# A change to a kernel

A Trainium2 kernel in raw Bass. Each change is traced through the code before it is run; then its result is given, and at the end why.

## The inputs

From the reference program:

~~~python
D_MODEL = 1024
BATCH = 1
SEQ = 1024
DEPTH = 1
CHUNK = 64
Q_BLOCK = 128
PLE_DIM = 256
DEEPNORM_ALPHA = (2 * DEPTH) ** 0.25
DEEPNORM_BETA = (8 * DEPTH) ** -0.25
LN_EPS = 1e-5
RMS_EPS = 1e-6
MIX_WIDTH = D_MODEL
HEAD_DIM = 64
POOL_WIDTH = MIX_WIDTH // 4
POOL_GROUPS = 4
POOL_GROUP_DIM = POOL_WIDTH // POOL_GROUPS
POOL_WINDOWS = (2, 4, 8, 16)
SSD_WIDTH = 3 * MIX_WIDTH // 8
SSD_HEADS = SSD_WIDTH // HEAD_DIM
SSD_GROUPS = 2
SSD_STATE = 128
SSD_CONV = 4
SSD_XBC_WIDTH = SSD_WIDTH + 2 * SSD_GROUPS * SSD_STATE
SB_WIDTH = MIX_WIDTH - POOL_WIDTH - SSD_WIDTH
SB_HEADS = SB_WIDTH // HEAD_DIM
COL_POOL = 0
COL_Z = COL_POOL + POOL_WIDTH
COL_XBC = COL_Z + SSD_WIDTH
COL_DT = COL_XBC + SSD_XBC_WIDTH
COL_Q = COL_DT + SSD_HEADS
COL_K = COL_Q + SB_WIDTH
COL_V = COL_K + SB_WIDTH
IN_COLS = COL_V + SB_WIDTH
D_FF = ((8 * D_MODEL // 3 + 255) // 256) * 256
FFN_CONV = 3
kernel_name = 'hybrid_pool_ssd_stickbreak_deepnorm_trunk'
_drawn_inputs = setup_inputs
def setup_inputs(seed: int = 0) -> dict:
    key = jax.random.key(seed)
    ks = jax.random.split(key, 26)
    def nrm(k, shape, scale):
        return jax.random.normal(k, shape, jnp.float32) * scale
    dt0 = jnp.exp(jax.random.uniform(ks[6], (DEPTH, SSD_HEADS), jnp.float32, np.log(1e-3), np.log(1e-1)))
    return {
        'x': nrm(ks[0], (BATCH, SEQ, D_MODEL), 1.0),
        'p': nrm(ks[1], (DEPTH, BATCH, SEQ, PLE_DIM), 1.0),
        'w_in': nrm(ks[2], (DEPTH, D_MODEL, IN_COLS), D_MODEL ** -0.5),
        'pool_w': nrm(ks[3], (DEPTH, POOL_GROUPS, POOL_GROUP_DIM, POOL_GROUP_DIM), POOL_GROUP_DIM ** -0.5),
        'pool_scale': 1.0 + nrm(ks[4], (DEPTH, POOL_WIDTH), 0.1),
        'ssd_conv_w': nrm(ks[5], (DEPTH, SSD_CONV, SSD_XBC_WIDTH), SSD_CONV ** -0.5),
        'ssd_conv_b': nrm(ks[7], (DEPTH, SSD_XBC_WIDTH), 0.01),
        'ssd_dt_bias': dt0 + jnp.log(-jnp.expm1(-dt0)),
        'ssd_a_log': jnp.log(jax.random.uniform(ks[8], (DEPTH, SSD_HEADS), jnp.float32, 1.0, 16.0)),
        'ssd_d': 1.0 + nrm(ks[9], (DEPTH, SSD_HEADS), 0.1),
        'ssd_norm_w': 1.0 + nrm(ks[10], (DEPTH, SSD_WIDTH), 0.05),
        'w_out': nrm(ks[11], (DEPTH, MIX_WIDTH, D_MODEL), MIX_WIDTH ** -0.5 * DEEPNORM_BETA),
        'ln1_g': 1.0 + nrm(ks[12], (DEPTH, D_MODEL), 0.05),
        'ln1_b': nrm(ks[13], (DEPTH, D_MODEL), 0.01),
        'ffn_w_up': nrm(ks[14], (DEPTH, D_MODEL, 2 * D_FF), D_MODEL ** -0.5),
        'ffn_conv_w': nrm(ks[15], (DEPTH, FFN_CONV, 2 * D_FF), FFN_CONV ** -0.5),
        'ffn_conv_b': nrm(ks[16], (DEPTH, 2 * D_FF), 0.01),
        'ffn_w_down': nrm(ks[17], (DEPTH, D_FF, D_MODEL), D_FF ** -0.5 * DEEPNORM_BETA),
        'ln2_g': 1.0 + nrm(ks[18], (DEPTH, D_MODEL), 0.05),
        'ln2_b': nrm(ks[19], (DEPTH, D_MODEL), 0.01),
        'ple_w_gate': nrm(ks[20], (DEPTH, D_MODEL, D_MODEL), D_MODEL ** -0.5),
        'ple_w_proj': nrm(ks[21], (DEPTH, PLE_DIM, D_MODEL), PLE_DIM ** -0.5 * DEEPNORM_BETA),
    }
def setup_inputs(seed=0):
    import zlib
    import numpy as np
    out = dict(_drawn_inputs(seed))
    spreads = {}
    factors = {'pool_scale': 2.836,
     'ssd_conv_b': 8.0,
     'ssd_d': 2.94,
     'ssd_norm_w': 3.986,
     'ln1_b': 5.434,
     'ffn_conv_b': 8.0,
     'ln2_b': 5.693}
    for name, (base, spread) in spreads.items():
        noise = np.random.default_rng([zlib.crc32(name.encode()), seed]).standard_normal(out[name].shape)
        drawn = base * np.exp(spread * noise) if base else spread * noise
        out[name] = __import__('jax').numpy.asarray(drawn.astype(out[name].dtype))
    for name, factor in factors.items():
        out[name] = (out[name] * factor).astype(out[name].dtype)
    return out
~~~

## The kernel

This version passes the check below. Parts that the changes do not touch are left out, as marked.

~~~python
from contextlib import ExitStack
import numpy as np
import concourse.bass as bass
from concourse import mybir
F32 = mybir.dt.float32
F32R = mybir.dt.float32r
I32 = mybir.dt.int32
SIGN = -2 ** 31
ALU = mybir.AluOpType
ACT = mybir.ActivationFunctionType
P = 128
D = 1024
S = 1024
HALF = 512
KT = D // P
MT = S // P
HEAD = 64
POOL_W = 256
SSD_W = 384
SSD_HEADS = 6
STATE = 128
CONV = 4
# ... lines 23 to 31 left out
SCALE = HEAD ** -0.5
PAIRS = 3
BIG = 3.0e38
NEG = -3.0e4
COL_Z = POOL_W
COL_XBC = COL_Z + SSD_W
COL_DT = COL_XBC + SSD_W + 4 * STATE
COL_Q = COL_DT + SSD_HEADS
# ... lines 40 to 46 stand in the diff
           "C": COL_XBC + SSD_W + 2 * STATE, "z": COL_Z, "p": 0}
TURNED = ["v0", "v1", "v2", "dt"]
UNITS = [("in", 0), ("in", 1)] + [("x", i) for i in range(KT)] + [("in", i) for i in range(2, len(IN_TILES))]
OUT_ORDER = [5, 6, 7, 0, 1, 3, 2, 4]
# ... lines 51 to 57 left out
UNIT = {u: n for n, u in enumerate(UNITS)}
RAWS = 2
RINGS = 3
RING_OF = {}
# ... lines 62 to 79 stand in the diff
    return n if n < UNIT[("x", 0)] else n - KT
def projection_plan():
    p = 0
    pro = []
# ... lines 84 to 90 left out
    by_step = []
    for g, window in enumerate(WINDOWS):
        pieces = []
        for i, name in enumerate(window):
# ... lines 95 to 114 stand in the diff
                used += cost[i]
                i += 1
            by_step.append(now)
        assert i == len(pieces)
    return pro, by_step
PROLOGUE, BY_STEP = projection_plan()
PLACE = {}
for _it in PROLOGUE + [x[0] for s in BY_STEP for x in s]:
    PLACE[(_it[1], _it[2]) if _it[0] != "turn" else ("turn%d" % _it[1], _it[2])] = _it[3]
DONE_AT = [[it for it, part, parts in s if part == parts - 1] for s in BY_STEP]
# ... lines 125 to 129 left out
SPLIT_AT = {}
for _r in range(5, len(IN_TILES)):
    SPLIT_AT.setdefault(STARTS[_r - 2] + 1, []).append(_r)
def evacuated_at(*names):
    return 1 + max(s for s, d in enumerate(DONE_AT) for it in d if it[:2] in names)
# ... lines 135 to 148 stand in the diff
def task_place(name):
    pairs = [t % 4 if t < TAIL else 2 + (t - TAIL) % 2 for t in range(len(TASKS))]
    t = TASKS.index(name)
    return pairs[t], pairs[:t].count(pairs[t])
# ... lines 153 to 159 left out
def build(nc, ctx, a, out):
    kb = 1024
    top = [2 * kb]
    def put(name, shape, dt=F32, at=None):
        size = -(-4 * int(np.prod(shape[1:])) // 32) * 32
        if at is None:
            at = top[0]
            top[0] += size
        assert at + size <= 229368, (name, at, size)
        return nc.alloc_sbuf_tensor_at(name, shape, dt, offset=at)
    def sem(name):
        return ctx.enter_context(nc.semaphore(name))
    raw = put("raw", [P, RAWS, D])
# ... lines 173 to 180 stand in the diff
    st = put("ln_stats", [P, MT, 16])
    x0 = top[0]
    xh = put("x_hi", [P, KT, S], F32R)
    xl = put("x_lo", [P, KT, S], F32R)
    mh = put("mix_hi", [P, KT, S], F32R, x0)
# ... lines 186 to 191 left out
    def over(name, shape, first, dt=F32, of=0):
        assert first + (4 * int(np.prod(shape[1:])) + of * kb) / (4 * kb) <= 28, name
        return put(name, shape, dt, slot0 + (4 * first + of) * kb)
    stage = over("x_stage", [P, KT, S], 0)
    ht = over("h_tiles", [P, len(H_TILES), S], 1)
    sets = [13, 7]
    qh = [over("q_hi%d" % i, [P, S], sets[i], F32R) for i in range(2)]
# ... lines 199 to 212 stand in the diff
    hs = over("states", [P, MT, SSD_W], 15)
    cb = over("cb", [P, 2, S], 18)
    wt = [over("decayed%d" % i, [P, 2, S], (20, 25)[i]) for i in range(2)]
    ce = [over("c_scaled%d" % i, [P, 2, S], (22, 13)[i]) for i in range(2)]
# ... lines 217 to 236 left out
    h2h = over("last_h_hi", [P, PER_CHUNK, S], 15, F32R)
    h2l = over("last_h_lo", [P, PER_CHUNK, S], 17, F32R)
    last_w = [[over("last_w%d%d" % (i, j), [P, D], s_, F32R) for j, s_ in enumerate(at)]
              for i, at in enumerate(((10, 23), (19, 20)))]
# ... lines 241 to 253 stand in the diff
    split_done = sem("split_done")
# ... lines 255 to 264 stand in the diff
    dt_v = sem("dt_v")
    dt_a = sem("dt_a")
    tap_done, conv_done, silu_done = sem("tap_done"), sem("conv_done"), sem("silu_done")
# ... lines 268 to 298 left out
    def wait_evacuated(eng, p):
        eng.wait_ge(p_free[p % 2], p // 2 + 1)
    def bank_of(p):
        return ps[:, p if p < 4 else p % 2, :]
    def unit_place(n, lo):
        kind, i = UNITS[n]
# ... lines 305 to 315 left out
    def wait_ring_free(eng, n, it=0):
        if n not in RING_OF or RING_OF[n] < RINGS:
            return
        kind, i = UNITS[BY_RING[RING_OF[n] - RINGS]]
        if kind == "in":
            eng.wait_ge(p_full, PLACE[(IN_TILES[i], 1)] + 1)
# ... lines 322 to 329 left out
    def hi(n, it=0):
# ... lines 331 to 335 left out
        nc.scalar.activation(unit_place(n, False), unit_raw(n), ACT.Copy).then_inc(hi_done, 1)
    def lo(n, it=0, eng=nc.vector):
# ... lines 338 to 346 left out
    def _(eng):
# ... lines 348 to 380 left out
        with eng.Fori(0, CHUNKS - 2) as it:
            for j in range(6):
# ... lines 383 to 385 left out
                src = a["u_up"][i + 4 * it] if kind == "up" else a["u_down"][i + 2 * it]
                eng.dma_start(raw[:, n % RAWS, :], src).then_inc(raw_in[n % RAWS], 16)
# ... lines 388 to 398 left out
    def _(eng):
        mm = nc.tensor.matmul
        def three(dst, w_hi, w_lo, x_hi, x_lo, first, last):
            mm(dst, w_hi, x_hi, start=first, stop=False)
            mm(dst, w_hi, x_lo, start=False, stop=False)
            return mm(dst, w_lo, x_hi, start=False, stop=last)
        def piece(it, part, parts):
            kind, name, h, p = it
            bank = bank_of(p)
            if part == 0 and p >= 4:
                wait_evacuated(eng, p - 2 if p >= 6 else p - 4)
            if kind == "tile":
# ... lines 411 to 415 left out
                for kt in range(part * KT // parts, (part + 1) * KT // parts):
                    c = slice(kt * P, (kt + 1) * P)
                    s_ = slice(h * HALF, (h + 1) * HALF)
                    if name == "dt":
                        mm(bank, wh[:, slot, c], xh[:, kt, s_], start=kt == 0, stop=False)
                        last = mm(bank, wh[:, slot, c], xl[:, kt, s_], start=False, stop=kt == KT - 1)
                    else:
                        last = three(bank, wh[:, slot, c], wl[:, slot, c], xh[:, kt, s_], xl[:, kt, s_],
                                     kt == 0, kt == KT - 1)
# ... lines 425 to 432 stand in the diff
                mm(bank[:, 0:DTN], table("tri_le"), sm[:, 5, :], start=True, stop=True)
                last = mm(bank[:, 64:64 + DTN], table("ones"), sm[:, 5, :], start=True, stop=True)
# ... lines 435 to 481 stand in the diff
            for kind, name, h, p in PROLOGUE[:4]:
                s_ = slice(h * HALF, (h + 1) * HALF)
                i = IN_TILES.index(name)
                last = three(bank_of(p), wh[:, i, c], wl[:, i, c], xh[:, kt, s_], xl[:, kt, s_],
                             kt == 0, kt == KT - 1)
                if kt == KT - 1:
                    last.then_inc(p_full, 1)
# ... lines 489 to 505 stand in the diff
            if before and name[:2] == "sp":
                eng.wait_ge(var_done, 1)
            elif before:
                eng.wait_ge(d_free[pair], before)
            return two(pair)
        def turn(dst, src):
            return nc.tensor.transpose(dst, src, table("ident"))
        def evacuated(name):
            pair, before = task_place(name)
            eng.wait_ge(d_free[pair], before + 1)
        def out_rows(m, kts):
# ... lines 517 to 521 left out
            for kt in kts:
# ... lines 523 to 525 left out
                elif kt < 5:
                    eng.wait_ge(ssd_split, (3, 2, 4).index(kt) + 1)
# ... lines 528 to 532 left out
        for name in TASKS:
# ... lines 534 to 558 left out
            dst = bank_pair(name)
# ... lines 560 to 628 left out
        def column_tile(item, slot, n, it=0, halves=(0, 1)):
# ... lines 630 to 672 left out
        def up(t, n, it=0):
# ... lines 674 to 690 left out
        def down(n, d, it=0):
            eng.wait_ge(split_done, n + 2 + 6 * it)
            eng.wait_ge(h_done, d // 8 + 2 + 2 * it)
            for k in range(16):
# ... lines 695 to 697 left out
                s_, c = slice(h * HALF, (h + 1) * HALF), slice(j * P, (j + 1) * P)
# ... lines 699 to 703 left out
        def last_down(n, d):
            def part(k, i):
                s_, c = slice(k // 8 * HALF, (k // 8 + 1) * HALF), slice(k % 8 * P, (k % 8 + 1) * P)
# ... lines 707 to 718 left out
            for k in range(16):
# ... lines 720 to 728 left out
                part(k, 3).then_inc(dn_full, 1)
# ... lines 730 to 732 left out
        def chunk(c, n, it=0):
# ... lines 734 to 747 left out
    def _(eng):
        act = nc.scalar.activation
        def evacuate(it):
            kind, name, h, p = it
            if kind == "sums" or (kind == "turn" and name == 3):
                return
            eng.wait_ge(p_full, p + 1)
# ... lines 755 to 782 stand in the diff
        hi(UNIT[("in", 3)])
# ... lines 784 to 808 stand in the diff
            if n in CONV_AT:
                j = CONV_AT.index(n)
                for hh_ in range(2):
                    wait_evacuated(eng, PLACE[(H_TILES[j], hh_)])
                if j:
                    eng.wait_ge(conv_done, j)
                act(cv[:, j, :], ht[:, j, :], ACT.Identity, scale=param("conv_w", 4 * j + 3),
                    bias=param("conv_b", j)).then_inc(tap_done, 1)
            if n == DT_AT + 1:
                eng.wait_ge(dt_v, 1)
                act(sm[:, 2, :], sm[:, 1, :], ACT.Exp).then_inc(dt_a, 1)
                eng.wait_ge(dt_a, 1)
                act(sm[:, 2, :], sm[:, 2, :], ACT.Ln, bias=1.0)
                act(sm[:, 4, :], param("a_log", 0, DTN), ACT.Exp).then_inc(dt_a, 1)
            if n == SUMS_AT:
# ... lines 824 to 835 stand in the diff
        meet(eng, 1)
        def task(name):
            eng.wait_ge(d_full, TASKS.index(name) + 1)
            pair = task_place(name)[0]
# ... lines 840 to 842 left out
        for g in range(2):
            src, free = task("bt%d" % g)
            act(bn[:, g, :, :].rearrange("p m n -> p (m n)"), src, ACT.Copy).then_inc(free, 1)
# ... lines 846 to 849 left out
        for g in range(2):
            src, free = task("cb%d" % g)
            act(cb[:, g, :], src, ACT.Copy).then_inc(free, 1)
        def exponents(h):
            eng.wait_ge(arg_done, h + 1)
            if h >= 4:
                eng.wait_ge(d_full, TASKS.index("yy0") + 1)
            elif h >= 2:
                eng.wait_ge(sb_split, 3)
                eng.wait_ge(d_full, TASKS.index("st3") + 1)
            act(wt[h // 2 % 2][:, h % 2, :], tmp[:, :], ACT.Exp).then_inc(wexp_done, 1)
            src, free = task("cu%d" % h)
            act(ce[h // 2 % 2][:, h % 2, :], src, ACT.Exp).then_inc(free, 1)
# ... lines 863 to 878 left out
        eng.wait_ge(d_full, TASKS.index("yy1") + 1)
        hi(UNIT[("out", 5)])
        hi(UNIT[("out", 6)])
        for k in range(2):
            src, free = task("po%d" % k)
            act(mh[:, k, :], src, ACT.Copy, scale=param("pool_scale", k)).then_inc(mixh, 1)
# ... lines 885 to 892 left out
        for k, unit in enumerate(OUT_ORDER[5:]):
# ... lines 894 to 896 left out
            act(mh[:, 2 + i, :], cv[:, i, :], ACT.Copy).then_inc(mixh, 1)
        def gain_bias(m):
            eng.wait_ge(t_full, m + 1)
            for kt in range(KT):
                last = act(acc[:, kt, m * P:(m + 1) * P], two(2 + m % 2)[:, kt * P:(kt + 1) * P], ACT.Identity,
                           scale=param("ln1_g", kt), bias=param("ln1_b", kt))
# ... lines 903 to 925 left out
        def tap(c, t, it=0):
# ... lines 927 to 935 left out
        def gate(c, i, it=0):
# ... lines 937 to 948 left out
        def chunk(c, n, it=0):
# ... lines 950 to 977 left out
        for h in range(2):
            eng.wait_ge(*((half_full, 1) if h == 0 else (u_full, LAST_UP + 1)))
            s_ = slice(h * HALF, (h + 1) * HALF)
            act(cf[:, 1, s_], two(LAST_UP % 2)[:, s_], ACT.Identity, scale=param("ff_w", 3 * (4 * c + 3) + 2),
                bias=param("ff_b", 4 * c + 3)).then_inc(half_tap, 1)
        for m in range(MT):
# ... lines 984 to 988 left out
            act(on[:, m % 4, :], two(m % 2), ACT.Identity, scale=st[:, m, 13:14],
                bias=st[:, m, 12:13]).then_inc(o_nrm, 1)
    @block.vector
    def _(eng):
        v = nc.vector
        chained = [0]
        def link(ins):
            chained[0] += 1
            ins.then_inc(dve_chain, 1)
            eng.wait_ge(dve_chain, chained[0])
        def evacuate(it):
            kind, name, h, p = it
            if kind == "sums":
                eng.wait_ge(p_full, p + 1)
                v.tensor_copy(sm[:, 6:8, :], ps[:, p % 2, 0:128].rearrange("p (k n) -> p k n", k=2)[:, :, 0:DTN]
                              ).then_inc(p_free[p % 2], 1)
                wait_evacuated(eng, p)
                v.tensor_tensor(sm[:, 8, :], sm[:, 7, :], sm[:, 6, :], ALU.subtract).then_inc(decay_done, 1)
            elif kind == "turn" and name == 3:
                eng.wait_ge(p_full, p + 1)
                f = slice(4 * h * SSD_HEADS, 4 * (h + 1) * SSD_HEADS)
                by_tile = lambda ap: ap.rearrange("p (m n) -> p m n", m=4)
                src = by_tile(ps[:, p % 2, :])
                link(v.tensor_tensor(by_tile(sm[:, 0, f]), src[:, :, 0:SSD_HEADS],
# ... lines 1013 to 1021 stand in the diff
        def split_dt(n):
            eng.wait_ge(hi_done, n + 1)
            second = lambda ap: ap.rearrange("p (k c) -> p k c", k=KT)[:, :, HEAD:HEAD + SSD_HEADS]
# ... lines 1025 to 1030 stand in the diff
        for it in PROLOGUE[:4]:
            evacuate(it)
        lo(UNIT[("in", 3)])
# ... lines 1034 to 1067 stand in the diff
                    split_dt(UNIT[("in", r)])
                else:
                    lo(UNIT[("in", r)])
            for j, at in enumerate(TAPS_AT):
                if n in at:
# ... lines 1073 to 1075 left out
                    ins = v.scalar_tensor_tensor(out=cv[:, j, b:], in0=ht[:, j, :S - b],
# ... lines 1077 to 1080 left out
                    else:
                        ins.then_inc(conv_done, 1)
            if n == DT_AT:
                wait_evacuated(eng, PLACE[("turn3", 1)])
                v.tensor_scalar(sm[:, 1, :].bitcast(I32), sm[:, 0, :].bitcast(I32), SIGN, None,
                                ALU.bitwise_or).then_inc(dt_v, 1)
            if n == DT_AT + 2:
# ... lines 1088 to 1090 left out
                v.scalar_tensor_tensor(out=sm[:, 5, :], in0=sm[:, 3, :], scalar=-1.0, in1=sm[:, 4, :],
                                       op0=ALU.mult, op1=ALU.mult).then_inc(dt_v, 1)
        meet(eng, 1)
        def task(name):
            eng.wait_ge(d_full, TASKS.index(name) + 1)
            pair = task_place(name)[0]
            return two(pair), d_free[pair]
        def evacuated(name):
            pair, before = task_place(name)
            eng.wait_ge(d_free[pair], before + 1)
        eng.wait_ge(dt_a, 4)
        for k in range(4):
            src, free = task("xt%d" % k)
            for c in range(2):
                ch = 2 * k + c
                ins = v.tensor_tensor(heads(xdt[:, ch, :]), heads(src[:, c * HALF:c * HALF + SSD_W]),
                                      per_head(3, ch), ALU.mult)
                (ins.then_inc(free, 1) if c else ins.then_inc(xdt_done, 1))
        def argument(h):
            src, _ = task("cu%d" % h)
            if h:
                eng.wait_ge(wexp_done, h)
            for c in range(MT):
                t = slice(c * P, (c + 1) * P)
                ins = v.scalar_tensor_tensor(out=tmp[:, t], in0=src[:, t],
                                             scalar=sm[:, 6, c * SSD_HEADS + h:c * SSD_HEADS + h + 1],
                                             in1=table("cap_le"), op0=ALU.subtract, op1=ALU.min)
            ins.then_inc(arg_done, 1)
        def decayed(h):
# ... lines 1120 to 1124 left out
            v.tensor_tensor(c_, c_, cv[:, 5 + g, :], ALU.mult).then_inc(wt_done, 1)
        def gated(i):
            src, free = task("yy%d" % i)
            eng.wait_ge(silu_done, 10)
            v.scalar_tensor_tensor(out=cv[:, i, :], in0=cv[:, i, :], scalar=param("ssd_d", i), in1=src,
                                   op0=ALU.mult, op1=ALU.add).then_inc(free, 1)
            evacuated("yy%d" % i)
            v.tensor_tensor(cv[:, i, :], cv[:, i, :], ht[:, 7 + i, :], ALU.mult).then_inc(hg_done, 1)
        for g in range(PAIRS):
            v.tensor_copy(mh[:, 5 + g, :], sb[:, g, :]).then_inc(mixh, 1)
        for k in range(4):
            src, free = task("st%d" % k)
            for c in range(2 if k < 3 else 1):
# ... lines 1138 to 1141 left out
                ins = v.tensor_tensor(hs[:, ch + 1, :], hs[:, ch + 1, :], src[:, c * HALF:c * HALF + SSD_W], ALU.add)
# ... lines 1143 to 1180 left out
        src, free = task("rm0")
# ... lines 1182 to 1244 left out
        def conv(c, t, it=0):
# ... lines 1246 to 1254 left out
        def product(c, i, it=0):
# ... lines 1256 to 1266 left out
        def add_down(c, it=0, by_half=False, ks=range(16)):
# ... lines 1268 to 1286 left out
        def chunk(c, n, it=0):
# ... lines 1288 to 1336 left out
        for m in range(MT):
# ... lines 1338 to 1345 left out
            v.scalar_tensor_tensor(out=st[:, m, 12:13], in0=st[:, m, 12:13], scalar=-1.0, in1=st[:, m, 13:14],
                                   op0=ALU.mult, op1=ALU.mult).then_inc(o_aff, 1)
# ... lines 1348 to 1350 left out
        v.tensor_tensor(on[:, m % 4, :], on[:, m % 4, :], lnb[:, :], ALU.add).then_inc(o_last, 1)
    @block.gpsimd
    def _(eng):
        g = nc.gpsimd
        chained = [0]
        def link(ins):
            chained[0] += 1
            ins.then_inc(pool_chain, 1)
            eng.wait_ge(pool_chain, chained[0])
        def doubled(dst, src, k, rows, done=None):
            link(g.tensor_copy(dst[rows, :k], src[rows, :k]))
            ins = g.tensor_tensor(dst[rows, k:], src[rows, k:], src[rows, :S - k], ALU.add)
            if done is None:
                link(ins)
            else:
                ins.then_inc(done, 1)
# ... lines 1367 to 1370 left out
        for ch in range(MT):
            if ch % 2:
                pair, before = task_place("xt%d" % (ch // 2))
                eng.wait_ge(d_free[pair], before + 1)
            else:
                eng.wait_ge(xdt_done, ch // 2 + 1)
            g.tensor_tensor(heads(xw[:, ch, :]), heads(xdt[:, ch, :]), per_head(8, ch),
                            ALU.mult).then_inc(xw_done, 1)
        every, upper = slice(0, P), slice(HEAD, P)
        def mean_and_rest(i):
            eng.wait_ge(pool_scaled, i + 1)
            link(g.tensor_tensor(pb[:, 0:16], pb[:, 0:16], table("pool_cnt")[:, 16 * i:16 * i + 16], ALU.mult))
            g.tensor_tensor(ht[:, 10 + i, :], pb[:, :], ht[:, 10 + i, :], ALU.subtract).then_inc(pooled, 1)
# ... lines 1384 to 1387 left out
        for k in range(PAIRS):
            eng.wait_ge(mixh, k + 1)
            g.tensor_tensor(ml[:, 5 + k, :], sb[:, k, :], mh[:, 5 + k, :].bitcast(F32),
                            ALU.subtract).then_inc(sb_split, 1)
# ... lines 1392 to 1400 left out
        for m in range(MT - 1):
            if m in GAIN_ON_VECTOR:
                eng.wait_ge(o_gain, GAIN_ON_VECTOR.index(m) + 1)
# ... lines 1404 to 1406 left out
            g.tensor_tensor(on[:, m % 4, :], on[:, m % 4, :], lnb[:, :], ALU.add).then_inc(o_bias, 1)
# ... lines 1408 to 1410 left out
def _tables():
    i, j = np.arange(P)[:, None], np.arange(P)[None, :]
    one = lambda c: np.broadcast_to(c, (P, P)).astype(np.float32)
    cnt = np.ones((P, P), np.float32)
    for tile in range(2):
# ... lines 1416 to 1424 stand in the diff
def _columns(v):
    return v.reshape(-1, P).T
def kernel(**inputs):
# ... lines 1428 to 1471 left out
~~~

## The check

Each version is built for the chip and then run in the instruction-level simulator with its race detector on. The run must end, and the outputs must be finite and agree with the reference within bounds. A version can fail by a data race, a semaphore race, a deadlock, NaN or inf, wrong values, a read of memory that it has not written, or a refusal by the build. The simulator fills memory that was never written with NaN and refuses most reads of bytes that still belong to an earlier tile.

## Change 1, to the kernel above

~~~diff
--- before.py
+++ after.py
@@ -40,7 +40,7 @@
 COL_K = COL_Q + 384
 COL_V = COL_K + 384
 H_TILES = ["x0", "x1", "x2", "B0", "B1", "C0", "C1", "z0", "z1", "z2", "p0", "p1"]
-WINDOWS = [["v1", "q1", "k1", "x0", "x1", "x2"], ["v2", "q2", "k2", "B0", "B1", "C0"],
+WINDOWS = [["x0", "v1", "q1", "k1", "x1", "x2"], ["B0", "v2", "q2", "k2", "B1", "C0"],
            ["dt", "C1", "z0", "z1", "z2", "p0", "p1"]]
 IN_TILES = ["v0", "q0", "k0"] + [t for w in WINDOWS for t in w]
 IN_COLS = {"q": COL_Q, "k": COL_K, "v": COL_V, "x": COL_XBC, "B": COL_XBC + SSD_W,
@@ -62,18 +62,21 @@
 for _n, _u in enumerate(UNITS):
     if _u[0] in ("in", "gate", "up", "down") and _n < len(UNITS) - 2:
         RING_OF[_n] = len(RING_OF)
-TABLES = ["ident", "ones", "tri_le", "mask_lt", "cap_lt", "cap_le", "neg_ge", "neg_lt",
+TABLES = ["ident", "ones", "tri_le", "cap_le", "cap_gt",
           "pool_cnt", "rms_0", "rms_1", "rms_2", "from_first", "from_last"]
-STEPS = [(g, qh, kb, hd) for g in range(PAIRS) for qh in range(2)
-         for kb in range(4 * qh + 3, -1, -1) for hd in range(2)]
-NSTEP = len(STEPS)
-PER_PAIR = NSTEP // PAIRS
-def first_col(n):
-    _, qh, kb, _ = STEPS[n]
-    return max(0, P * kb - HALF * qh)
-def on_diagonal(n):
-    _, qh, kb, _ = STEPS[n]
-    return kb >= 4 * qh
+Z_TICKS = (0, 3, 6, 14, 17, 23, 25, 29)
+BLOCK_TICK = {3: 6, 2: 17, 1: 25, 0: 31}
+PER_PAIR = 30
+NTICK = PAIRS * PER_PAIR
+Z_AT = {PER_PAIR * g + t: MT * g + i for g in range(PAIRS) for i, t in enumerate(Z_TICKS)}
+AV_TASKS = [(g, k, kb) for g in range(PAIRS) for k in (3, 2, 1, 0) for kb in range(2 * k + 1, -1, -1)]
+TASK_AT = {PER_PAIR * g + BLOCK_TICK[k] + 2 * k + 1 - kb: i for i, (g, k, kb) in enumerate(AV_TASKS)}
+TASKS_A_PAIR = len(AV_TASKS) // PAIRS
+LAG = 4
+def z_block(n):
+    return n // MT, MT - 1 - n % MT
+def weight_column(b):
+    return {7: 0, 6: 2048, 5: 3840, 4: 0, 3: 1280, 2: 2304, 1: 3072, 0: 3584}[b]
 def ple_item(kind, j):
     return (2 * j if j > 1 else j) + (0 if kind == "gate" else 1 if j > 1 else 2)
 def raw_place(n):
@@ -95,20 +98,22 @@
             for h in range(2):
                 it = ("tile", name, h, p)
                 p += 1
-                pieces += [(it, 0, 2), (it, 1, 2)]
+                pieces += [(it, part, 4) for part in range(4)]
             if name == "z2":
                 pieces.append((("sums", "sums", 0, p), 0, 1))
                 p += 1
-            if (name[0] == "q" and i == 1) or (name == "C1" and g == 2):
+            if (name[0] == "q" and i == 2) or (name == "C1" and g == 2):
                 for hh in range(2):
                     pieces.append((("turn", g + 1, hh, p), 0, 1))
                     p += 1
-        cost = [1 if it[0] == "sums" else 2 if it[0] == "turn" else 8 if it[1] == "dt" else 12
+        cost = [1 if it[0] == "sums" else 2 if it[0] == "turn" else 4 if it[1] == "dt" else 6
                 for it, _, _ in pieces]
+        share = [8 if PER_PAIR * g + s in TASK_AT or s in (3, 4, 5, 14) else 5 for s in range(PER_PAIR)]
         used, i = 0, 0
         for s in range(PER_PAIR):
             now = []
-            while i < len(pieces) and (used + cost[i] / 2 <= (s + 1) * sum(cost) / PER_PAIR or s == PER_PAIR - 1):
+            while i < len(pieces) and (used + cost[i] / 2 <= sum(share[:s + 1]) * sum(cost) / sum(share)
+                                       or s == PER_PAIR - 1):
                 if any(part == parts - 1 and it[3] == pieces[i][0][3] - 2 for it, part, parts in now):
                     break
                 now.append(pieces[i])
@@ -135,14 +140,14 @@
 CONV_AT, TAPS_AT = [], []
 for _name in H_TILES[:7]:
     CONV_AT.append(max([evacuated_at(("tile", _name)) + 1] + [t[-1] + 1 for t in TAPS_AT[-1:]]))
-    TAPS_AT.append([s for s in range(CONV_AT[-1] + 1, NSTEP) if s not in SPLIT_AT][:CONV - 1])
+    TAPS_AT.append([s for s in range(CONV_AT[-1] + 1, NTICK) if s not in SPLIT_AT][:CONV - 1])
 DT_AT = evacuated_at(("turn", 3)) + 1
 SUMS_AT = 2 + next(s for s, d in enumerate(DONE_AT) if any(it[0] == "sums" for it in d))
 GAIN_ON_VECTOR = (3, 5, 6, 7)
 LAST_UP = 2 * KT + 4 * CHUNKS - 1
 BY_RING = {r: n for n, r in RING_OF.items()}
-QK_ORDER = [(it[1], it[2]) for it in PROLOGUE + [i for d in DONE_AT for i in d]
-            if it[0] == "tile" and it[1][0] in "qk"]
+HI_ORDER = [(it[0], it[1], it[2]) for it in PROLOGUE + [i for d in DONE_AT for i in d]
+            if (it[0] == "tile" and it[1][0] in "qk") or (it[0] == "turn" and it[1] < PAIRS)]
 TASKS = ["xt0", "xt1", "bt0", "bt1", "xt2", "xt3", "st0", "st1", "st2", "st3", "cb0", "cb1", "cu0", "cu1",
          "cu2", "cu3", "yy0", "cu4", "cu5", "yy1", "po0", "po1", "yy2", "rm0", "sp0", "sp2"]
 TAIL = TASKS.index("rm0")
@@ -173,8 +178,8 @@
     wh = put("w_hi", [P, RINGS, D], F32R)
     wl = put("w_lo", [P, RINGS, D], F32R)
     tab = put("tables", [P, len(TABLES), P])
-    neg_ge = put("neg_ge_r", [P, P], F32R)
-    neg_lt = put("neg_lt_r", [P, P], F32R)
+    ul = put("weights_t_lo", [P, HALF], F32R)
+    zero = put("zero", [P, 1])
     pool_w = put("pool_w", [P, 2, P])
     par = put("params", [P, N_PARAMS])
     sm = put("small", [P, 10, DTN])
@@ -199,14 +204,12 @@
     ql = [over("q_lo%d" % i, [P, S], sets[i] + 1, F32R) for i in range(2)]
     kh = [over("k_hi%d" % i, [P, S], sets[i] + 2, F32R) for i in range(2)]
     kl = [over("k_lo%d" % i, [P, S], sets[i] + 3, F32R) for i in range(2)]
-    vn = [over("v_nat%d" % i, [P, MT, P], sets[i] + 4) for i in range(2)]
-    vt = over("v_t", [P, S], 12)
-    zs = over("z_scaled", [P, 3, HALF], 18)
-    sph = over("sp_hi", [P, 3, HALF], 18, F32R, 6)
-    spl = over("sp_lo", [P, 3, HALF], 18, F32R, 12)
-    na = over("abs_z", [P, 2, HALF], 18, F32, 18)
-    u = over("weights", [P, 2, HALF], 18, F32, 22)
-    sp = over("softplus", [P, HALF], 18, F32, 26)
+    vh = [over("v_hi%d" % i, [P, MT, P], sets[i] + 4, F32R) for i in range(2)]
+    vl = [over("v_lo%d" % i, [P, MT, P], sets[i] + 5, F32R) for i in range(2)]
+    vt = [over("v_t%d" % i, [P, S], sets[i] + 5) for i in range(2)]
+    dtt = over("dt_t", [P, S], sets[1] + 3)
+    wts = over("weights", [P, 5376], 19)
+    uh = over("weights_t_hi", [P, HALF], 19, F32R, 21)
     sb = over("sb_out", [P, PAIRS, S], 25)
     cv = over("conv", [P, 7, S], 0)
     bn = over("b_natural", [P, 2, MT, P], 13)
@@ -241,13 +244,17 @@
     ps = ctx.enter_context(nc.psum_tensor("ps", [P, 8, HALF], F32))
     def two(i):
         return ps[:, 2 * i:2 * i + 2, :].rearrange("p b n -> p (b n)")
+    def scores(hd):
+        return two(1 + hd)
+    def weights(hd, b):
+        c = weight_column(b) + hd * (b + 1) * P
+        return wts[:, c:c + (b + 1) * P]
     def table(name):
         return tab[:, TABLES.index(name), :]
     def param(name, i=0, n=1):
         c = PARAMS[name] + i
         return par[:, c:c + n]
     const_in = sem("const_in")
-    const_r = sem("const_r")
     x_raw = [sem("x_raw%d" % i) for i in range(KT)]
     raw_in = [sem("raw_in%d" % i) for i in range(RAWS)]
     hi_done = sem("hi_done")
@@ -255,10 +262,9 @@
     barrier = sem("barrier")
     p_full = sem("p_full")
     p_free = [sem("p_free%d" % i) for i in range(2)]
-    qk_hi = sem("qk_hi")
-    z_full, zs_done = sem("z_full"), sem("zs_done")
-    e_done, l_done, lo_done = sem("e_done"), sem("l_done"), sem("lo_done")
-    tri_full, u_done, w_done, av_done = sem("tri_full"), sem("u_done"), sem("w_done"), sem("av_done")
+    qkv_hi = sem("qkv_hi")
+    z_full, z_masked, beta_done, w_done = sem("z_full"), sem("z_masked"), sem("beta_done"), sem("w_done")
+    wt_full, wt_hi, wt_lo, av_done = sem("wt_full"), sem("wt_hi"), sem("wt_lo"), sem("av_done")
     o_out = sem("o_out")
     dve_chain = sem("dve_chain")
     pool_chain = sem("pool_chain")
@@ -425,8 +431,9 @@
             elif kind == "turn":
                 for hh_ in range(2):
                     wait_evacuated(eng, PLACE[(TURNED[name], hh_)])
+                src = dtt if TURNED[name] == "dt" else vt[name % 2]
                 for j in range(4):
-                    last = nc.tensor.transpose(bank[:, j * P:(j + 1) * P], vt[:, (4 * h + j) * P:(4 * h + j + 1) * P],
+                    last = nc.tensor.transpose(bank[:, j * P:(j + 1) * P], src[:, (4 * h + j) * P:(4 * h + j + 1) * P],
                                                table("ident"))
             else:
                 eng.wait_ge(dt_v, 2)
@@ -435,47 +442,48 @@
             if part == parts - 1:
                 last.then_inc(p_full, 1)
         def z_scores(n):
-            g, q_half, key, hd = STEPS[n]
-            if n % PER_PAIR == 0:
+            g, b = z_block(n)
+            if b == MT - 1:
                 for name in ("q%d" % g, "k%d" % g):
                     for h in range(2):
                         wait_evacuated(eng, PLACE[(name, h)])
-            if n >= 2:
-                eng.wait_ge(zs_done, n - 1)
-            r = slice(HEAD * hd, HEAD * hd + HEAD)
-            kc = slice(key * P, (key + 1) * P)
-            c0 = first_col(n)
-            qc = slice(q_half * HALF + c0, (q_half + 1) * HALF)
-            s_ = g % 2
-            three(ps[:, 2 + n % 2, c0:], kh[s_][r, kc], kl[s_][r, kc], qh[s_][r, qc], ql[s_][r, qc],
-                  True, True).then_inc(z_full, 1)
-        def suffix(n):
-            hd, c0 = STEPS[n][3], first_col(n)
-            first = STEPS[n][2] == 4 * STEPS[n][1] + 3
-            eng.wait_ge(lo_done, n + 1)
-            dst = ps[:, 4 + hd, c0:]
-            mm(dst, neg_ge[:, :], sph[:, n % 3, c0:], start=first, stop=False, skip_group_check=True)
-            mm(dst, neg_ge[:, :], spl[:, n % 3, c0:], start=False, stop=True,
-               skip_group_check=True).then_inc(tri_full, 1)
-        def rest_and_values(n):
-            g, q_half, key, hd = STEPS[n]
-            c0 = first_col(n)
-            eng.wait_ge(u_done, n + 1)
-            if key:
-                dst = ps[:, 4 + hd, c0:]
-                mm(dst, neg_lt[:, :], sph[:, n % 3, c0:], start=False, stop=False, skip_group_check=True)
-                mm(dst, neg_lt[:, :], spl[:, n % 3, c0:], start=False, stop=True, skip_group_check=True)
-            first = key == 4 * q_half + 3
-            o = 2 * g + q_half
-            if first and o >= 2:
-                eng.wait_ge(o_out, o - 1)
-            if first and q_half == 0:
+            if n:
+                eng.wait_ge(w_done, 2 * n)
+            s_, qc = g % 2, slice(b * P, (b + 1) * P)
+            for c0 in range(0, (b + 1) * P, HALF):
+                kc = slice(c0, min(c0 + HALF, (b + 1) * P))
+                for i, (q_, k_) in enumerate(((qh, kh), (qh, kl), (ql, kh))):
+                    for hd in range(2):
+                        r = slice(HEAD * hd, HEAD * hd + HEAD)
+                        last = mm(ps[:, 2 + 2 * hd + c0 // HALF, 0:kc.stop - c0], q_[s_][r, qc], k_[s_][r, kc],
+                                  start=i == 0, stop=i == 2)
+            last.then_inc(z_full, 1)
+        def turn_weights(i):
+            g, k, kb = AV_TASKS[i]
+            eng.wait_ge(w_done, 2 * (MT * g + MT - 2 * k))
+            if i:
+                eng.wait_ge(wt_lo, i)
+            for hd in range(2):
+                for j in range(2):
+                    if 2 * k + j >= kb:
+                        last = nc.tensor.transpose(ps[:, 6, (2 * hd + j) * P:(2 * hd + j + 1) * P],
+                                                   weights(hd, 2 * k + j)[:, kb * P:(kb + 1) * P], table("ident"))
+            last.then_inc(wt_full, 1)
+        def values(i):
+            g, k, kb = AV_TASKS[i]
+            eng.wait_ge(wt_lo, i + 1)
+            first = kb == 2 * k + 1
+            if first and i:
+                eng.wait_ge(o_out, 4 * g + 3 - k)
+            if first and k == 3:
                 for h in range(2):
                     wait_evacuated(eng, PLACE[("turn%d" % g, h)])
-            eng.wait_ge(w_done, n + 1)
-            r = slice(HEAD * hd, HEAD * hd + HEAD)
-            mm(ps[r, 6 + o % 2, c0:], vn[g % 2][:, key, r], u[:, n % 2, c0:], start=first, stop=True,
-               skip_group_check=True).then_inc(av_done, 1)
+            for hd in range(2):
+                c = slice(2 * hd * P + (P if first else 0), (2 * hd + 2) * P)
+                for j, (v_, u_) in enumerate(((vh, uh), (vh, ul), (vl, uh))):
+                    last = mm(ps[:, 7, c], v_[g % 2][:, kb, :], u_[:, c], start=first and hd == 0 and j == 0, stop=True,
+                              skip_group_check=True)
+            last.then_inc(av_done, 1)
         for kt in range(KT):
             eng.wait_ge(split_done, UNIT[("x", kt)] + 1)
             c = slice(kt * P, (kt + 1) * P)
@@ -489,17 +497,16 @@
         for it in PROLOGUE[4:]:
             if it[0] == "turn":
                 eng.wait_ge(const_in, 48)
-                eng.wait_ge(const_r, 1)
             piece(it, 0, 1)
-        for n in range(-2, NSTEP):
-            if n >= 0:
-                suffix(n)
-            if n + 2 < NSTEP:
-                z_scores(n + 2)
-            for pc in (BY_STEP[0] if n == -1 else BY_STEP[n] if n > 0 else []):
+        for t in range(NTICK + LAG):
+            if t in Z_AT:
+                z_scores(Z_AT[t])
+            if t - 1 in TASK_AT:
+                values(TASK_AT[t - 1])
+            if t in TASK_AT:
+                turn_weights(TASK_AT[t])
+            for pc in (BY_STEP[t] if t < NTICK else []):
                 piece(*pc)
-            if n >= 0:
-                rest_and_values(n)
         meet(eng, 1)
         def bank_pair(name):
             pair, before = task_place(name)
@@ -755,28 +762,28 @@
             bank = bank_of(p)
             s_ = slice(h * HALF, (h + 1) * HALF)
             if kind == "turn":
-                act(vn[name % 2][:, 4 * h:4 * h + 4, :].rearrange("p m n -> p (m n)"), bank,
-                    ACT.Copy).then_inc(p_free[p % 2], 1)
+                act(vh[name % 2][:, 4 * h:4 * h + 4, :].rearrange("p m n -> p (m n)"), bank,
+                    ACT.Copy).then_inc(qkv_hi, 1)
             elif name in H_TILES:
-                if name == "p1":
+                if name == "z2":
                     for hh_ in range(2):
                         wait_evacuated(eng, PLACE[("turn3", hh_)])
+                if name in ("p0", "p1"):
+                    eng.wait_ge(av_done, 2 * TASKS_A_PAIR)
                 act(ht[:, H_TILES.index(name), s_], bank, ACT.Copy).then_inc(p_free[p % 2], 1)
             elif name in TURNED:
                 g = TURNED.index(name)
-                if g:
-                    for hh_ in range(2):
-                        wait_evacuated(eng, PLACE[("turn%d" % (g - 1), hh_)])
-                act(vt[:, s_], bank, ACT.Copy).then_inc(p_free[p % 2], 1)
+                if name == "v2":
+                    eng.wait_ge(av_done, TASKS_A_PAIR)
+                dst = dtt if name == "dt" else vt[g % 2]
+                act(dst[:, s_], bank, ACT.Copy).then_inc(p_free[p % 2], 1)
             else:
                 g = int(name[1])
-                act((qh if name[0] == "q" else kh)[g % 2][:, s_], bank, ACT.Copy).then_inc(qk_hi, 1)
+                act((qh if name[0] == "q" else kh)[g % 2][:, s_], bank, ACT.Copy).then_inc(qkv_hi, 1)
         for n in range(UNIT[("in", 2)]):
             hi(n)
         eng.wait_ge(const_in, 48)
-        act(neg_ge[:, :], table("neg_ge"), ACT.Copy)
-        act(neg_lt[:, :], table("neg_lt"), ACT.Copy).then_inc(const_r, 1)
-        nc.scalar.preload_act_table_set("natural_log_exp_and_others")
+        nc.scalar.preload_act_table(ACT.Sigmoid)
         hi(UNIT[("in", 2)])
         for it in PROLOGUE[:4]:
             evacuate(it)
@@ -784,25 +791,35 @@
         hi(UNIT[("in", 4)])
         for it in PROLOGUE[4:]:
             evacuate(it)
-        for n in range(-2, NSTEP + 1):
-            if 0 <= n + 1 < NSTEP:
-                k, c0 = n + 1, first_col(n + 1)
-                eng.wait_ge(zs_done, k + 1)
-                act(na[:, k % 2, c0:], na[:, k % 2, c0:], ACT.Exp, scale=-1.0).then_inc(e_done, 1)
-                eng.wait_ge(e_done, k + 1)
-                act(na[:, k % 2, c0:], na[:, k % 2, c0:], ACT.Ln, bias=1.0).then_inc(l_done, 1)
-            if 0 <= n < NSTEP:
-                c0 = first_col(n)
-                eng.wait_ge(u_done, n + 1)
-                act(u[:, n % 2, c0:], u[:, n % 2, c0:], ACT.Exp).then_inc(w_done, 1)
-            if 0 <= n + 2 < NSTEP:
-                k, c0 = n + 2, first_col(n + 2)
-                eng.wait_ge(z_full, k + 1)
-                if k >= 3:
-                    eng.wait_ge(u_done, k - 2)
-                act(zs[:, k % 3, c0:], ps[:, 2 + k % 2, c0:], ACT.Copy, scale=SCALE)
-                act(na[:, k % 2, c0:], ps[:, 2 + k % 2, c0:], ACT.Abs, scale=SCALE).then_inc(zs_done, 1)
-            for it in (DONE_AT[n - 1] if 1 <= n <= NSTEP else []):
+        def sticks(n, hd):
+            _, b = z_block(n)
+            keys = (b + 1) * P
+            z = scores(hd)[:, 0:keys]
+            if hd == 0:
+                eng.wait_ge(z_masked, n + 1)
+            act(weights(hd, b), z, ACT.Sigmoid, scale=SCALE)
+            act(z, z, ACT.Sigmoid, scale=-SCALE).then_inc(beta_done, 1)
+        def outputs(g, k):
+            eng.wait_ge(av_done, TASKS_A_PAIR * g + sum(2 * j + 2 for j in range(k, 4)))
+            q = slice(2 * k * P, (2 * k + 2) * P)
+            act(sb[0:HEAD, g, q], ps[0:HEAD, 7, 0:2 * P], ACT.Copy)
+            act(sb[HEAD:P, g, q], ps[HEAD:P, 7, 2 * P:4 * P], ACT.Copy).then_inc(o_out, 1)
+        for n in range(NTICK + LAG):
+            if n in TASK_AT:
+                i = TASK_AT[n]
+                c0 = 0 if AV_TASKS[i][2] < 2 * AV_TASKS[i][1] + 1 else P
+                pair = lambda ap: ap.rearrange("p (h n) -> p h n", h=2)[:, :, c0:]
+                eng.wait_ge(wt_full, i + 1)
+                act(pair(uh[:, :]), pair(ps[:, 6, :]), ACT.Copy).then_inc(wt_hi, 1)
+            if n in Z_AT:
+                sticks(Z_AT[n], 0)
+                if z_block(Z_AT[n])[1] < 4:
+                    sticks(Z_AT[n], 1)
+            elif n - 1 in Z_AT and z_block(Z_AT[n - 1])[1] >= 4:
+                sticks(Z_AT[n - 1], 1)
+            if n - 2 in TASK_AT and AV_TASKS[TASK_AT[n - 2]][2] == 0:
+                outputs(*AV_TASKS[TASK_AT[n - 2]][:2])
+            for it in (DONE_AT[n - 1] if 1 <= n <= NTICK else []):
                 evacuate(it)
             for r in SPLIT_AT.get(n, []):
                 hi(UNIT[("in", r)])
@@ -824,12 +841,7 @@
                 eng.wait_ge(decay_done, 1)
                 act(sm[:, 8, :], sm[:, 8, :], ACT.Exp).then_inc(dt_a, 1)
                 act(sm[:, 9, :], sm[:, 7, :], ACT.Exp).then_inc(dt_a, 1)
-            if n >= 1 and STEPS[n - 1][2] == 0 and STEPS[n - 1][3] == 1:
-                g, q_half = STEPS[n - 1][:2]
-                eng.wait_ge(av_done, n)
-                act(sb[:, g, q_half * HALF:(q_half + 1) * HALF], ps[:, 6 + q_half, :],
-                    ACT.Copy).then_inc(o_out, 1)
-            if n == NSTEP - 1:
+            if n == NTICK + LAG - 1:
                 eng.wait_ge(conv_done, 7)
                 for j in range(3):
                     act(cv[:, j, :], cv[:, j, :], ACT.Silu).then_inc(silu_done, 1)
@@ -1013,9 +1025,15 @@
                                      by_tile(param("dt_bias", 4 * h * SSD_HEADS, 4 * SSD_HEADS)), ALU.add))
                 v.tensor_tensor(by_tile(sm[:, 0, f]), by_tile(sm[:, 0, f]), src[:, :, HEAD:HEAD + SSD_HEADS],
                                 ALU.add).then_inc(p_free[p % 2], 1)
+            elif kind == "turn":
+                eng.wait_ge(qkv_hi, HI_ORDER.index((kind, name, h)) + 1)
+                blocks = slice(4 * h, 4 * h + 4)
+                v.tensor_tensor(vl[name % 2][:, blocks, :].rearrange("p m n -> p (m n)"), bank_of(p),
+                                vh[name % 2][:, blocks, :].rearrange("p m n -> p (m n)").bitcast(F32),
+                                ALU.subtract).then_inc(p_free[p % 2], 1)
             elif kind == "tile" and name[0] in "qk":
                 g, s_ = int(name[1]), slice(h * HALF, (h + 1) * HALF)
-                eng.wait_ge(qk_hi, QK_ORDER.index((name, h)) + 1)
+                eng.wait_ge(qkv_hi, HI_ORDER.index((kind, name, h)) + 1)
                 hi_, lo_ = (qh, ql) if name[0] == "q" else (kh, kl)
                 v.tensor_tensor(lo_[g % 2][:, s_], bank_of(p), hi_[g % 2][:, s_].bitcast(F32),
                                 ALU.subtract).then_inc(p_free[p % 2], 1)
@@ -1025,6 +1043,7 @@
             h_, l_ = unit_place(n, False), unit_place(n, True)
             link(v.tensor_tensor(l_, unit_raw(n), h_.bitcast(F32), ALU.subtract))
             v.tensor_copy(second(h_), second(l_).bitcast(F32)).then_inc(split_done, 1)
+        link(v.memset(zero[:, :], 0.0))
         for n in range(UNIT[("in", 2)] + 1):
             lo(n)
         eng.wait_ge(const_in, 48)
@@ -1034,34 +1053,37 @@
         lo(UNIT[("in", 4)])
         for it in PROLOGUE[4:]:
             evacuate(it)
-        for n in range(-2, NSTEP + 1):
-            if 0 <= n < NSTEP:
-                c0, hd = first_col(n), STEPS[n][3]
-                eng.wait_ge(tri_full, n + 1)
-                if n >= 2:
-                    eng.wait_ge(av_done, n - 1)
-                ins = v.tensor_tensor(u[:, n % 2, c0:], zs[:, n % 3, c0:], ps[:, 4 + hd, c0:], ALU.add)
-                if on_diagonal(n):
-                    link(ins)
-                    d = u[:, n % 2, c0:c0 + P]
-                    ins = v.tensor_tensor(d, d, table("cap_lt"), ALU.min)
-                ins.then_inc(u_done, 1)
-            if 0 <= n + 1 < NSTEP:
-                k, c0 = n + 1, first_col(n + 1)
-                eng.wait_ge(l_done, k + 1)
-                if k:
-                    eng.wait_ge(lo_done, k)
-                link(v.scalar_tensor_tensor(out=sp[:, c0:], in0=zs[:, k % 3, c0:], scalar=0.0,
-                                            in1=na[:, k % 2, c0:], op0=ALU.max, op1=ALU.add))
-                if on_diagonal(k):
-                    d = sp[:, c0:c0 + P]
-                    link(v.tensor_tensor(d, d, table("mask_lt"), ALU.mult))
-                if k >= 3:
-                    eng.wait_ge(av_done, k - 2)
-                link(v.tensor_copy(sph[:, k % 3, c0:], sp[:, c0:]))
-                v.tensor_tensor(spl[:, k % 3, c0:], sp[:, c0:], sph[:, k % 3, c0:].bitcast(F32),
-                                ALU.subtract).then_inc(lo_done, 1)
-            for it in (DONE_AT[n - 1] if 1 <= n <= NSTEP else []):
+        def remains(n, hd):
+            _, b = z_block(n)
+            keys = (b + 1) * P
+            z = scores(hd)[:, 0:keys]
+            eng.wait_ge(beta_done, 2 * n + hd + 1)
+            link(v.tensor_tensor_scan(z[:, ::-1], z[:, ::-1], zero[:, 0:1].broadcast_to([P, keys]), 1.0,
+                                      ALU.mult, ALU.add))
+            w = weights(hd, b)[:, 0:keys - 1]
+            v.tensor_tensor(w, w, z[:, 1:keys], ALU.mult).then_inc(w_done, 1)
+        for n in range(NTICK + LAG):
+            if n in Z_AT:
+                b = z_block(Z_AT[n])[1]
+                eng.wait_ge(z_full, Z_AT[n] + 1)
+                c0 = b % 4 * P
+                z = ps[:, 2 + b // 4:5 + b // 4:2, c0:c0 + P]
+                v.tensor_tensor(z, z, table("cap_gt").unsqueeze(1).broadcast_to([P, 2, P]),
+                                ALU.min).then_inc(z_masked, 1)
+            if n in TASK_AT:
+                i = TASK_AT[n]
+                c0 = 0 if AV_TASKS[i][2] < 2 * AV_TASKS[i][1] + 1 else P
+                pair = lambda ap: ap.rearrange("p (h n) -> p h n", h=2)[:, :, c0:]
+                eng.wait_ge(wt_hi, i + 1)
+                v.tensor_tensor(pair(ul[:, :]), pair(ps[:, 6, :]), pair(uh[:, :]).bitcast(F32),
+                                ALU.subtract).then_inc(wt_lo, 1)
+            if n - 1 in Z_AT:
+                remains(Z_AT[n - 1], 0)
+                if z_block(Z_AT[n - 1])[1] < 4:
+                    remains(Z_AT[n - 1], 1)
+            elif n - 2 in Z_AT and z_block(Z_AT[n - 2])[1] >= 4:
+                remains(Z_AT[n - 2], 1)
+            for it in (DONE_AT[n - 1] if 1 <= n <= NTICK else []):
                 evacuate(it)
             for r in SPLIT_AT.get(n, []):
                 if IN_TILES[r] == "dt":
@@ -1416,9 +1438,8 @@
         for half in range(2):
             w = (2, 4, 8, 16)[2 * tile + half]
             cnt[HEAD * half:HEAD * half + HEAD, 16 * tile:16 * tile + 16] = w / np.minimum(np.arange(16) + 1, w)
-    t = {"ident": one(i == j), "ones": one(i >= 0), "tri_le": one(i <= j), "mask_lt": one(i < j),
-         "cap_lt": np.where(i < j, BIG, NEG), "cap_le": np.where(i <= j, BIG, NEG),
-         "neg_ge": -one(i >= j), "neg_lt": -one(i < j),
+    t = {"ident": one(i == j), "ones": one(i >= 0), "tri_le": one(i <= j),
+         "cap_le": np.where(i <= j, BIG, NEG), "cap_gt": np.where(i > j, BIG, NEG / SCALE),
          "rms_0": one(j < HEAD), "rms_1": one((i < HEAD) == (j < HEAD)), "rms_2": one(j >= HEAD),
          "from_first": one(i == 0), "from_last": one(i == P - 1), "pool_cnt": cnt}
     return np.concatenate([t[k].astype(np.float32) for k in TABLES], axis=1)
~~~

### Trace

1. The hunks, in order.
- `WINDOWS`: `x0` and `B0` move to the front of windows 0 and 1.
- Schedule: `STEPS` is replaced by `Z_AT`, `TASK_AT`, `NTICK = 90`, `LAG = 4`, `weight_column`; `TABLES` goes from 14 to 11.
- `projection_plan`: four parts per tile half, new `share`.
- `TAPS_AT` ends at `NTICK`; `HI_ORDER` adds the v turns.
- `neg_ge`, `neg_lt` leave; `ul`, `zero` arrive.
- Overlays: `vh`, `vl`, `vt`, `dtt`, `wts`, `uh`.
- `scores(hd)`: banks 2-3 and 4-5; `const_r` leaves.
- Semaphores: `qkv_hi`, `z_masked`, `beta_done`, `wt_full`, `wt_hi`, `wt_lo`.
- PE turn source; `z_scores` (banks 2-5), `turn_weights` (bank 6), `values` (bank 7); tick loop.
- ACT: evacuation waits, Sigmoid preload, `sticks`, `outputs`; the Silu block moves to tick 93.
- DVE: `vl` evacuation, memset of `zero`, mask, `ul`, `remains`.
- Table `cap_gt`.

2. Space. The `put` area changes by +2048 (`ul`) +32 (`zero`) −1536 (three tables) −1024 = −480 bytes. `wts` is 21504 bytes, slots 19 to 24.25. `uh` takes 24.25 to 24.75, below `sb` at 25. Both `over` asserts hold.

3. Operands. The mask, the `ul` and `vl` subtractions, the scan and the `w * z` product each take one PSUM tensor input, and the PSUM writes are fp32. That is within the rules of the Trainium skill's "PSUM — Partial Sum Buffer". The two heads of `z_scores` are different row tiles and write banks `2 + 2 * hd + c0 // HALF`, so they never share a bank. On a scan with step −1 over PSUM, and on `preload_act_table`, the Trainium skill does not say; this stays open. `zero` is written by `link(v.memset(...))` before its first read.

4. The schedule for pair 0. Scores n = 0..7 (b = 7..0) sit at ticks 0, 3, 6, 14, 17, 23, 25, 29. Pair 1 starts with `Z_AT[30] = 8`. Tasks: k=3 at ticks 6-13, k=2 at 17-22, k=1 at 25-28, k=0 at 31-32. The last task of pair 2 is at tick 92.

5. Does `sticks` overwrite weights that are still being transposed? Columns: b7 0-2048, b6 2048-3840, b5 3840-5376, b4 0-1280, b3 1280-2304, b2 2304-3072, b1 3072-3584, b0 3584-3840. b4 (tick 14) reuses b7, last transposed at tick 13. b7 of pair 1 (tick 30) reuses b4 and b3, last read at 22 and 28. b6 of pair 1 (tick 33) reuses b1 and b0, last read at 32. The PSUM page states that matmuls complete in program order, so `z_full`, then `z_masked`, orders each write behind those transposes.

6. Bank 6, `uh`, `ul`. The chain is `wt_full`, `wt_hi`, `wt_lo`, and `turn_weights(i)` waits `wt_lo >= i`. `values(i-1)` is issued before `turn_weights(i)` in the same tick or earlier, so `wt_full >= i+1` covers its reads of `uh` and `ul`. The first task of a block writes only the j=1 columns, and `pair(...)` and `c` skip the others.

7. Bank 7. `start` is set once per block, on the first matmul. It clears the bank's bits, so head 1 and the later columns overwrite on first touch. `o_out >= 4g + 3 - k` gives 1 for (0,2); `outputs(0,3)` runs at ACT tick 15, before `values` at tick 18.

8. Overlays. `vl[s]` shares its slot with `vt[s]`. Turn h reads columns 512h onward, and the `vl` write of that half follows `p_full` and `qkv_hi`. `v2`, `p0`, `p1` carry `av_done` waits of 20 and 40, the task counts of pairs 0 and 0-1.

9. Neighbours on ACT. In `sticks` the first activation reads `z` and the second rewrites `z` with no wait between them. This is write-after-read on a FIFO queue, with the writer itself streaming the same elements later. Whether the detector objects cannot be settled from the printed lines; it is a possible report at tick 0, not a certain one. DVE works on banks 2-3 only after `beta_done`, while ACT is on banks 4-5.

10. The `w_done` chain. `z_scores(n)` has `eng.wait_ge(w_done, 2 * n)`. In the DVE tick the order is: mask (`eng.wait_ge(z_full, Z_AT[n] + 1)`), `ul`, then `remains`. So both `remains` of score n−1 must be issued in a DVE tick strictly before the tick of score n.
- Score 1, tick 3, needs 2: `remains(0, ·)` at ticks 1 and 2. Met.
- Score 2, tick 6, needs 4: ticks 4 and 5. Met.
- Score 3, tick 14, needs 6: ticks 7 and 8. Met.
- Score 4, tick 17, needs 8: ticks 15 and 16. Met.
- Score 5, tick 23, needs 10: b=3, both at tick 18. Met.
- Score 6, tick 25, needs 12: both at tick 24. Met.
- Score 7, tick 29, needs 14: both at tick 26. Met.
- Score 8, tick 30, needs 16: `remains(7, 0)` and `remains(7, 1)` come from `if n - 1 in Z_AT`, that is n = 30.

11. Tick 30 in detail. DVE enters `if n in Z_AT` first and waits `z_full >= 9`. `z_full` stands at 8 after score 7. Its ninth increment is the last matmul of `z_scores(8)`, which PE issues only after `w_done >= 16`. `w_done` stands at 14, and its only printed incrementer is `remains`, whose two calls for score 7 lie behind the blocked DVE wait. ACT at tick 30 waits `z_masked >= 9` in `sticks(8, 0)`. PE waits on DVE and DVE waits on PE, on every schedule.

12. The tail. `outputs` fires when `n - 2 in TASK_AT`. The last task is at tick 92, which needs n = 94, but `range(NTICK + LAG)` ends at 93. `outputs(2, 0)` is never issued, so `sb[:, 2, 0:256]` gets no value before `v.tensor_copy(mh[:, 5 + g, :], sb[:, g, :])`. This lies after `meet(eng, 1)`, beyond the stop of step 11.

13. Removed waits. `const_r` goes with its two copies; `const_in >= 48` still guards the tables on PE, ACT and DVE. `STARTS` and `meet` are in lines left out.

14. Weighing. The cycle at tick 30 is certain and is met at the change from pair 0 to pair 1. Ahead of it stand only possibilities: a refusal of the reversed scan or the preload call, or a report on the pair of activations in `sticks`. The missing last `outputs` comes later and is not reached. The forecast is a deadlock, with PE waiting for `w_done >= 16` and DVE for `z_full >= 9`.

Verdict before the run: it deadlocks (chance of passing: 1 in 100).

### Result

The version deadlocked.

~~~text
DeadlockException: Deadlock detected!
simulate(): machine quiescent with 52 timeline(s) still parked — deadlock:
  core 0 I-1175: parked on SemWait { wait: SyncWait { sync_type: semaphore, id: 121, ant_name: Some("w_done"), wait_mode: sem_ge_imm, wait_value: Some(16), wait_reg: None }, receive_overhead_ns: 29 }
  core 0 I-172: parked on SemWait { wait: SyncWait { sync_type: semaphore, id: 112, ant_name: Some("split_done"), wait_mode: sem_ge_imm, wait_value: Some(20), wait_reg: None }, receive_overhead_ns: 0 }
  core 0 I-5488: parked on SemWait { wait: SyncWait { sync_type: semaphore, id: 119, ant_name: Some("z_masked"), wait_mode: sem_ge_imm, wait_value: Some(9), wait_reg: None }, receive_overhead_ns: 8 }
~~~

## Trying a fix

Steps 10 and 11 found this: PE is parked on `w_done` 16, ACT on `z_masked` 9. The last entry of `Z_TICKS` must precede tick 29, so that `remains` of score 7 comes before the tick-30 mask. Step 12's missing `outputs(2, 0)` needs one more tick of `LAG`.

~~~diff
--- before.py
+++ after.py
@@ -65,5 +65,5 @@
 TABLES = ["ident", "ones", "tri_le", "cap_le", "cap_gt",
           "pool_cnt", "rms_0", "rms_1", "rms_2", "from_first", "from_last"]
-Z_TICKS = (0, 3, 6, 14, 17, 23, 25, 29)
+Z_TICKS = (0, 3, 6, 14, 17, 23, 25, 28)
 BLOCK_TICK = {3: 6, 2: 17, 1: 25, 0: 31}
 PER_PAIR = 30
@@ -73,5 +73,5 @@
 TASK_AT = {PER_PAIR * g + BLOCK_TICK[k] + 2 * k + 1 - kb: i for i, (g, k, kb) in enumerate(AV_TASKS)}
 TASKS_A_PAIR = len(AV_TASKS) // PAIRS
-LAG = 4
+LAG = 5
 def z_block(n):
     return n // MT, MT - 1 - n % MT
~~~

Score 7 moves to tick 28: it needs `w_done` 14, given by tick 26, and its `remains` run at tick 29, before the mask of score 8. Block 0 still starts at tick 31, so the projection plan is unchanged. `LAG = 5` admits tick 94, where `outputs(2, 0)` and the Silu block run. The main risk is a fault later than tick 30 that the deadlock hid, in the second and third pairs or after `meet`. Chance of passing: 83 in 100.

The patched version passed the check.

The run confirms that the patched version ends and passes; it was not run on a chip. The patch cures the deadlock by order: `remains` of score 7 come at tick 29. It gives up no part of the change, only moves one score of each pair a tick earlier and adds a tick to the loops. `LAG = 5` was not tested alone, so its need rests on the printed arithmetic of step 12.

## Why change 1 failed

The rule comes from the code: the mask branch stands ahead of `remains` in a DVE tick, and `z_scores` waits for every earlier `remains`. Both `remains` of a score must therefore be issued in a DVE tick before the next score's tick. That takes a gap of at least 3 ticks after a score with b≥4, and of at least 2 after one with b<4, across the wrap to the next pair too.

Before the change no hand-written table set these gaps. Each step had its own tick, and `z_scores(k)` waited for `zs_done` of step k−2, which ACT gave two ticks earlier.

The tail has its own rule: the loop must reach the last task's tick plus 2, here 94, for `outputs` to be issued.

A chip would hang too (not run): the Trainium skill, "Debugging Trainium Hangs", lists unsatisfiable semaphore waits as a cause.

The trace in hindsight. The forecast of the verdict was right, and steps 10 and 11, which decided it, hold. One sentence of step 9 is false as written: DVE does not touch banks 2-3 only after `beta_done`, because the mask writes `ps[:, 2 + b // 4:5 + b // 4:2, c0:c0 + P]` (banks 2 and 4, or 3 and 5) after `z_full` and before `z_masked`. ACT waits for `z_masked` in `sticks`, so this did not bear on the verdict. The patched version leaves the reversed scan, `preload_act_table` (step 3) and the activation pair in `sticks` (step 9) unchanged, so neither the build nor the simulator rejects them; on a chip they were not run. The second fault, of step 12, was not reached in the failing run, and the patched version lacks it: its last task is at tick 92 in a loop that ends at 94. Step 13 left `STARTS` and `meet` open as left-out lines; the verdict did not rest on them.

To carry over. When a hand-written tick table drives several engine loops, check each gap between entries, including the wrap from one pair's last tick to the next pair's first. Within a tick, confirm that no engine waits for the new item ahead of the increments that the producer of that item needs. Check as well that the loops run long enough for the work that trails the last entry.
